# A change to a kernel

A Trainium2 kernel in raw Bass. Each change is traced through the code before it is run; then its result is given, and at the end why.

## The inputs

From the reference program:

~~~python
D_MODEL = 1024
BATCH = 1
SEQ = 1024
DEPTH = 1
N_META = 16
D_CONV = D_MODEL
CONV_WIDTH = 31
HG_HEADS = 8
HG_DK = 128
HG_DV = D_MODEL // HG_HEADS
D_HK = HG_HEADS * HG_DK
D_HV = HG_HEADS * HG_DV
CHUNK = 64
EPS = 1e-6
SPLIT_SIZES = (D_CONV, D_CONV, D_CONV, D_HK, D_HK, D_HV, D_HV, D_MODEL, D_MODEL)
D_IN = D_CONV * 3 + D_HK * 2 + D_HV * 2 + D_MODEL * 2
_first_inputs = first_inputs
_narrow_inputs = first_inputs
LEFT_CHUNKS = 8
BAND = (LEFT_CHUNKS + 1) * CHUNK
ATT_HEAD_DIM = 64
ATT_HEADS = D_MODEL // 128
ATT_WIDTH = ATT_HEADS * ATT_HEAD_DIM
REL_CLIP = 128
CONV_CH = D_MODEL // 4
CONV_K = 3
SG_WIDTH = D_MODEL // 4
SG_GROUPS = 4
SG_GROUP_DIM = SG_WIDTH // SG_GROUPS
SG_BLOCK = 128
GROUP_DIM = 64
MIX_WIDTH = ATT_WIDTH + CONV_CH + SG_WIDTH
N_GROUPS = MIX_WIDTH // GROUP_DIM
IN_WIDTH = 3 * ATT_WIDTH + 3 * CONV_CH + 2 * SG_WIDTH
D_FF = 4 * D_MODEL
_first_inputs_2 = second_inputs
_narrow_inputs_2 = second_inputs
D_MIX = D_MODEL
OFF_Q = 0
def setup_inputs(seed=0):
    out = dict(first_inputs(seed))
    for name, value in second_inputs(seed + 1).items():
        if name != "x":
            out[name + "_2"] = value
    for name, value in third_inputs(seed + 2).items():
        if name != "x":
            out[name + "_3"] = value
    return out
def setup_inputs(seed=0):
    import zlib
    import numpy as np
    out = dict(_drawn_inputs(seed))
    spreads = {}
    factors = {'rel_bias_2': 2.765}
    for name, (base, spread) in spreads.items():
        noise = np.random.default_rng([zlib.crc32(name.encode()), seed]).standard_normal(out[name].shape)
        drawn = base * np.exp(spread * noise) if base else spread * noise
        out[name] = __import__('jax').numpy.asarray(drawn.astype(out[name].dtype))
    for name, factor in factors.items():
        out[name] = (out[name] * factor).astype(out[name].dtype)
    return out
~~~

## The kernel

This version passes the check below. Parts that the changes do not touch are left out, as marked.

~~~python
from contextlib import ExitStack
import numpy as np
import concourse.bass as bass
from concourse import mybir
F = mybir.dt.float32
FR = mybir.dt.float32r
I32 = mybir.dt.int32
ACT = mybir.ActivationFunctionType
ALU = mybir.AluOpType
AX = mybir.AxisListType.X
P = 128
D_MODEL = 1024
T = 1024
KT = 8
META = 16
TM = T + META
TAPS = 31
HIST = TAPS - 1
EPS = 1e-6
LN_EPS = 1e-5
HALVES = (64, 32, 16, 8, 4, 2, 1)
ALPHA = 2.0 ** 0.25
NEG = -1e30
BAND = 640
VECS = {}
# ... lines 26 to 32 left out
NVEC = _n
CONSTS = {}
# ... lines 35 to 40 left out
NCONST = _n
class Lane:
    def __init__(self, eng, sem):
        self.eng, self.sem, self.count, self.seen = eng, sem, 0, {}
    def after(self, *tokens):
        for t in tokens:
            if t is None:
                continue
            if isinstance(t, list):
                self.after(*t)
                continue
            sem, value = t
            if self.seen.get(id(sem), 0) < value:
                self.eng.wait_ge(sem, value)
                self.seen[id(sem)] = value
        return self.eng
    def mark(self, instruction):
        self.count += 1
        instruction.then_inc(self.sem, 1)
        return (self.sem, self.count)
class Port:
    def __init__(self, lane, sem):
        self.lane, self.sem, self.count = lane, sem, 0
    def start(self, out, in_, *tokens):
        if self.count:
            self.lane.after((self.sem, self.count))
        self.lane.after(*tokens)
        self.count += 16
        self.lane.eng.dma_start(out, in_).then_inc(self.sem, 16)
        return (self.sem, self.count)
class Slot:
    def __init__(self, ap):
        self.ap, self.free = ap, []
class Ring:
    def __init__(self, slots):
        self.slots, self.n = slots, 0
    def take(self):
        s = self.slots[self.n % len(self.slots)]
        self.n += 1
        return s
def program(nc, A, stage=99):
    ctx = ExitStack()
    def sem(name):
        return ctx.enter_context(nc.semaphore(name))
    PE = Lane(nc.tensor, sem("pe_done"))
    VE = Lane(nc.vector, sem("dve_done"))
    SE = Lane(nc.scalar, sem("act_done"))
    GP = Lane(nc.gpsimd, sem("pool_done"))
    SP = Lane(nc.sync, sem("sp_done"))
    def sb(name, shape, dt=F, scope=ctx):
        return scope.enter_context(nc.sbuf_tensor(name, shape, dt))
# ... lines 92 to 98 left out
    psum = ctx.enter_context(nc.psum_tensor("psum", [P, 8, 512], F))
    def V(name, i=0, n=1):
        return vec[:, VECS[name][0] + i:VECS[name][0] + i + n]
    def C(name, parts=P):
        a, w = CONSTS[name]
        return cst[0:parts, a:a + w]
    ident, ones = C("ident"), C("ones")
    selA8 = C("selA8").rearrange("p (h m) -> p h m", h=8)
    selB8 = C("selB8", 8).rearrange("p (h m) -> p h m", h=8)
    selA4 = C("selA4").rearrange("p (t m) -> p t m", t=4)
    selB4 = C("selB4", 8).rearrange("p (t m) -> p t m", t=4)
    pairs = Ring([Slot(psum[:, 0:2, :]), Slot(psum[:, 2:4, :])])
    small = Slot(psum[:, 4, :])
    aux = Ring([Slot(psum[:, 5, :]), Slot(psum[:, 6, :]), Slot(psum[:, 7, :])])
    load_port = Ring([Port(SP, sem(f"ld{i}")) for i in range(4)])
    store_port = Ring([Port(SP, sem(f"st{i}")) for i in range(4)])
    w_port = [Port(SP, sem(f"wt{i}")) for i in range(2)]
    stores = []
    def load(out, in_, *tokens):
        return load_port.take().start(out, in_, *tokens)
    def store(out, in_, *tokens):
        t = store_port.take().start(out, in_, *tokens)
        stores.append(t)
        return t
    def act(out, in_, func, *tokens, **kw):
        return SE.mark(SE.after(*tokens).activation(out, in_, func, **kw))
    def tt(out, a, b, op, *tokens, lane=None):
        lane = lane or VE
        return lane.mark(lane.after(*tokens).tensor_tensor(out, a, b, op))
    def ts(out, a, s1, s2, op0, op1, *tokens):
        if s2 is None:
            return VE.mark(VE.after(*tokens).tensor_scalar(out, a, s1, None, op0))
        return VE.mark(VE.after(*tokens).tensor_scalar(out, a, s1, s2, op0, op1))
    def stt(out, a, s, b, op0, op1, *tokens):
        return VE.mark(VE.after(*tokens).scalar_tensor_tensor(out, a, s, b, op0, op1))
    def copy(out, in_, *tokens):
        return VE.mark(VE.after(*tokens).tensor_copy(out, in_))
    def recip(out, in_, *tokens):
        return VE.mark(VE.after(*tokens).reciprocal(out, in_))
    def zero(out, value, *tokens):
        return VE.mark(VE.after(*tokens).memset(out, value))
    def fp(ap):
        return ap.bitcast(F)
    jobs = []
    def pump(n=1):
        for _ in range(n):
            if not jobs:
                return
            try:
                next(jobs[0])
            except StopIteration:
                jobs.pop(0)
    def drain_jobs():
        while jobs:
            pump()
    def finish(job):
        while job in jobs:
            pump()
    NSLAB = A["wts"].shape[0]
    raw_free = [[], []]
# ... lines 159 to 161 left out
    def w_fetch(i):
        if i < NSLAB and i not in raw_got:
            raw_got[i] = w_port[i % 2].start(raw[:, i % 2, :], A["wts"][i], raw_free[i % 2])
    def w_split(i):
        if i < NSLAB and i not in w_got:
            w_fetch(i)
            s = i % 2
            a = act(wh[:, s, :], raw[:, s, :], ACT.Copy, raw_got[i], w_free[s])
            b = tt(wl[:, s, :], raw[:, s, :], fp(wh[:, s, :]), ALU.subtract, a, w_free[s], lane=GP)
            raw_free[s] = [a, b]
            w_got[i] = [a, b]
    slab_no = [0]
    def next_slab():
        i = slab_no[0]
        slab_no[0] += 1
        w_split(i)
        w_fetch(i + 1)
        w_split(i + 1)
        w_fetch(i + 2)
        return i
    h_ready = [[] for _ in range(KT)]
    h_free = [[] for _ in range(KT)]
    def three(i, k):
        s = i % 2
        a, b = wh[:, s, k * 128:(k + 1) * 128], wl[:, s, k * 128:(k + 1) * 128]
        return a, b
    def gemm_fm(meta=False, last=False, src=None, ready=None, nk=KT, koff=0, slab=None, base=0):
        own = slab is None
        i = next_slab() if own else slab
        srch, srcl = src or (hh, hl)
        ready = h_ready if ready is None else ready
        off = META if src is None else 0
        pr = pairs.take()
        PE.after(w_got[i], pr.free)
        if meta:
            PE.after(small.free)
        frees = []
        for k in range(nk):
            PE.after(ready[k])
            a, b = three(i, k + base)
            n = 0
            for w, x in ((a, srch), (b, srch), (a, srcl)):
                first, final = k == 0 and n == 0, k == nk - 1 and n == 2
                for j in range(2):
                    ins = nc.tensor.matmul(pr.ap[:, j, :], w, x[:, k, off + j * 512:off + (j + 1) * 512],
                                           start=first, stop=final)
                if meta:
                    ins = nc.tensor.matmul(small.ap[:, 0:META], w, x[:, k, 0:META], start=first, stop=final)
                n += 1
            if last and k < nk - 1:
                frees.append([PE.mark(ins)])
            if k < nk - 1:
                pump()
        done = PE.mark(ins)
        frees.append([done])
        if own:
            w_free[i % 2] = [done]
        if last:
            for k in range(nk):
                h_free[k] = frees[k]
        pump()
        return pr, done, i
    def gemm_tm(meta=False, last=False):
        i = next_slab()
        pr = pairs.take()
        PE.after(w_got[i], pr.free, *h_ready)
        if meta:
            PE.after(small.free)
        tiles = [(pr.ap[:, t // 4, (t % 4) * 128:(t % 4) * 128 + 128], META + t * 128, 128) for t in range(8)]
        if meta:
            tiles.append((small.ap[0:META, 128:256], 0, META))
        for n, (out, c0, w) in enumerate(tiles):
            for k in range(KT):
                a, b = three(i, k)
                for q, (x, y) in enumerate(((hh, a), (hh, b), (hl, a))):
                    ins = nc.tensor.matmul(out, x[:, k, c0:c0 + w], y, start=(k == 0 and q == 0),
                                           stop=(k == KT - 1 and q == 2))
            if n < 8:
                pump()
        done = PE.mark(ins)
        w_free[i % 2] = [done]
        if last:
            for k in range(KT):
                h_free[k] = [done]
        return pr, done
    def put_h(k, src, *tokens, c0=META, n=T):
        a = act(hh[:, k, c0:c0 + n], src, ACT.Copy, *tokens, h_free[k])
        b = tt(hl[:, k, c0:c0 + n], src, fp(hh[:, k, c0:c0 + n]), ALU.subtract, a, *tokens)
        return [a, b]
    t_vec = load(vec[:, :], A["vec"])
    t_cst = load(cst[:, :], A["cst"])
    for ln in (PE, VE, SE, GP):
        ln.after(t_vec, t_cst)
    def flat(ap):
        return ap.rearrange("p a b -> p (a b)")
    O = B0 = sb("B0", [P, KT, T])
    s0 = ExitStack()
    X0 = sb("X0", [P, KT, TM], F, s0)
    sq0 = sb("sq0", [P, 2, TM], F, s0)
    R0 = sb("R0", [P, TM], F, s0)
    def sums(tiles, sqs, width, lhs=ones, square=True, rows=P, meta=False, tag=None):
        pr = pairs.take()
        PE.after(pr.free)
        if meta:
            PE.after(small.free)
        n = len(tiles)
        for t, (ap, toks) in enumerate(tiles):
            if square:
                q = sqs.take()
                a = act(q.ap[:, 0:width], ap, ACT.Square, toks, q.free)
                src = q.ap
            else:
                a, src = toks, ap
            PE.after(a)
            l = lhs(t) if callable(lhs) else lhs
            off = META if meta else 0
            for j in range(2):
                ins = nc.tensor.matmul(pr.ap[0:rows, j, :], l, src[:, off + j * 512:off + (j + 1) * 512],
                                       start=(t == 0), stop=(t == n - 1))
            if meta:
                ins = nc.tensor.matmul(small.ap[0:rows, 0:META], l, src[:, 0:META],
                                       start=(t == 0), stop=(t == n - 1))
            d = PE.mark(ins)
            if square:
                q.free = [d]
        return pr, d
    tx = [load(X0[:, k, :], A["xin"][k]) for k in range(KT)]
    sqr = Ring([Slot(sq0[:, i, :]) for i in range(2)])
    pr, d = sums([(X0[:, k, :], tx[k]) for k in range(KT)], sqr, TM, meta=True)
    a = act(R0[:, META:TM], flat(pr.ap), ACT.Sqrt, d, scale=1.0 / 1024, bias=EPS)
    b = act(R0[:, 0:META], small.ap[:, 0:META], ACT.Sqrt, d, scale=1.0 / 1024, bias=EPS)
    pr.free, small.free = [a], [b]
    r = recip(R0[:, :], R0[:, :], a, b)
    for k in range(KT):
        c = stt(X0[:, k, :], X0[:, k, :], V("norm_g", k), R0[:, :], ALU.mult, ALU.mult, r, tx[k], d)
# ... lines 297 to 313 left out
    lbv = sb("lbv", [P, 4, 8], F, s1)
    t_mask = load(flat(masks[:, :, :]), A["masks"], s0_done)
    z1 = zero(rmask[:, :], 1.0, s0_done)
    z2 = zero(rmask[:, META:TM].rearrange("p (c t) -> p c t", c=8)[:, :, 0:1], 0.0, z1)
    mx = tt(lbv[:, 0, :], V("lb0", 0, 8), V("lb1", 0, 8), ALU.max, s0_done)
    l0 = tt(lbv[:, 1, :], V("lb0", 0, 8), lbv[:, 0, :], ALU.subtract, mx)
    l1 = tt(lbv[:, 2, :], V("lb1", 0, 8), lbv[:, 0, :], ALU.subtract, mx)
    e0 = act(lbv[:, 1, :], lbv[:, 1, :], ACT.Exp, l0)
    e1 = act(lbv[:, 2, :], lbv[:, 2, :], ACT.Exp, l1)
    l2 = tt(lbv[:, 0, :], lbv[:, 1, :], lbv[:, 2, :], ALU.add, e0, e1)
    l3 = recip(lbv[:, 0, :], lbv[:, 0, :], l2)
    l4 = tt(lbv[:, 1, :], lbv[:, 1, :], lbv[:, 0, :], ALU.mult, l3)
    l5 = ts(lbv[:, 2, :], lbv[:, 1, :], -1.0, 1.0, ALU.mult, ALU.add, l4)
    lb_ready = [l4, l5]
    LB = lbv[:, 1, :]
    OML = lbv[:, 2, :]
    wk = Ring([Slot(work[:, i, :]) for i in range(4)])
    Aslot, kdslot, sslot = Slot(Ab), Slot(kdT), Slot(Sb)
    hd_free = [[], []]
    o_ready = [None] * 8
    A4 = lambda ap: ap.rearrange("p (c t) -> p c t", c=8)
    def half(ap, hs):
        v = ap.rearrange("p (n b) -> p n b", b=2 * hs)
        return v[:, :, 0:hs], v[:, :, hs:2 * hs]
    def hgrn(h, s, tf, tq, tv):
        f, kk, q, v = fb[:, s, :], kb[:, s, :], qb[:, s, :], vb[:, s, :]
        a = ts(f, f, OML[:, h:h + 1], LB[:, h:h + 1], ALU.mult, ALU.add, tf, lb_ready)
        tk = ts(kk, f, -1.0, 1.0, ALU.mult, ALU.add, a, hd_free[s])
        a = ts(f, f, 2.0 ** -63, None, ALU.max, None, a, tk)
        yield
        a = act(f, f, ACT.Ln, a)
        w = wk.take()
        cum = w.ap
        tb = VE.mark(VE.after(a, z2, w.free).tensor_tensor_scan(cum, rmask[:, :], f, 0.0, ALU.mult, ALU.add))
        tb = copy(f, cum, tb)
        w.free = [tb]
        yield
        bx, kx = f[:, META:TM], kk[:, META:TM]
        lastb = A4(bx)[:, :, 127:128]
        te1 = act(ebl[:, s, 0:1], f[:, META - 1:META], ACT.Exp, tb, hd_free[s])
        te2 = act(ebl[:, s, 1:9], lastb.rearrange("p c o -> p (c o)"), ACT.Exp, tb, hd_free[s])
        w = wk.take()
        c1 = tt(A4(w.ap[:, META:TM]), lastb.to_broadcast([P, 8, 128]), A4(bx), ALU.subtract, tb, w.free)
        c2 = tt(w.ap[:, 0:META], f[:, META - 1:META].to_broadcast([P, META]), f[:, 0:META], ALU.subtract,
                tb, w.free)
        e = act(w.ap, w.ap, ACT.Exp, c1, c2)
        kd = tt(w.ap, w.ap, kk, ALU.mult, e, tk)
        yield
        yield
        kfree = []
        for half_ in range(2):
            x = aux.take()
            PE.after(kd, x.free)
            for c in range(4):
                ins = nc.tensor.transpose(x.ap[:, c * 128:(c + 1) * 128],
                                          w.ap[:, META + (4 * half_ + c) * 128:META + (4 * half_ + c + 1) * 128],
                                          ident)
            d = PE.mark(ins)
            g = act(kdT[:, half_ * 512:(half_ + 1) * 512], x.ap, ACT.Copy, d, kdslot.free)
            x.free = [g]
            kfree.append(g)
            yield
        x = aux.take()
        PE.after(x.free)
        d = PE.mark(nc.tensor.transpose(x.ap[0:META, 0:128], w.ap[:, 0:META], ident))
        w.free = [d]
        gm = act(kdm[:, :], x.ap[0:META, 0:128], ACT.Copy, d, kdslot.free)
        x.free = [gm]
        yield
        x = aux.take()
        PE.after(x.free, gm, tv)
        d = PE.mark(nc.tensor.matmul(x.ap[:, 0:128], kdm[:, :], vm[:, s, :], start=True, stop=True))
        ss = copy(Sb[:, 0:128], x.ap[:, 0:128], d, sslot.free)
        x.free = [ss]
        yield
        for g in range(2):
            x = aux.take()
            PE.after(x.free, kfree[g])
            n = 4 if g == 0 else 3
            for c in range(4 * g, 4 * g + n):
                ins = nc.tensor.matmul(x.ap[:, (c % 4) * 128:(c % 4 + 1) * 128], kdT[:, c * 128:(c + 1) * 128],
# ... lines 395 to 402 left out
        kdslot.free = [d]
# ... lines 404 to 470 left out
        w2.free = [d]
        Aslot.free, sslot.free = [d], [d]
# ... lines 473 to 480 left out
        pr.free, small.free = [a], [b]
        tf = [a, b]
        pr, d, _ = gemm_fm()
        tq = act(qb[:, s, :], flat(pr.ap), ACT.Silu, d, hd_free[s])
        pr.free = [tq]
# ... lines 486 to 488 left out
        pr.free, small.free = [a], [b]
# ... lines 490 to 493 left out
    GR = nc.dram_tensor("keep_gr", [KT, P, T], F, kind="Internal").ap()
    GC = nc.dram_tensor("keep_gc", [KT, P, T], F, kind="Internal").ap()
    SZ = nc.dram_tensor("keep_sz", [KT, P, T], F, kind="Internal").ap()
    gr_kept, gc_kept, sz_kept = [None] * 8, [None] * 8, [None] * 8
    def gate_out(buf, dram, m, func):
        pr, d, _ = gemm_fm()
        a = act(buf.ap, flat(pr.ap), func, d, buf.free)
        pr.free = [a]
        t = store(dram[m], buf.ap, a)
        buf.free = [t]
        return t
    gbuf = Ring([Slot(qb[:, 0, :]), Slot(vb[:, 0, :])])
    for g in gbuf.slots:
        g.free = [hd_free[0]]
# ... lines 508 to 521 left out
        q.free = [s1_done]
    pr, d = sums([(O[:, h, :], [o_ready[h]]) for h in range(8)], tr, T, lhs=lambda h: selA8[:, h, :], rows=8)
    a = act(R8[:, :], flat(pr.ap[0:8, :, :]), ACT.Sqrt, d, s1_done, scale=1.0 / 128, bias=EPS)
    pr.free = [a]
# ... lines 526 to 530 left out
        q.free = [za, s1_done]
# ... lines 532 to 537 left out
        pr.free, small.free = [a], [b]
# ... lines 539 to 541 left out
        pr.free, small.free = [a2], [b2]
        t = tt(u.ap[:, HIST - META:], u.ap[:, HIST - META:], w.ap, ALU.mult, a, b, a2, b2)
        w.free = [t]
# ... lines 545 to 547 left out
        u.free = [c]
# ... lines 549 to 552 left out
        pr.free = [a]
# ... lines 554 to 561 left out
        q.free = [t]
        o_ready[m] = t
        sz_kept[m] = gate_out(tr.take(), SZ, m, ACT.Silu)
    def conv_norm():
# ... lines 566 to 593 left out
        R = sg[:, 0, 0:T]
        for j in range(2):
            a = act(R[:, j * 512:(j + 1) * 512], xs[j].ap, ACT.Sqrt, d, sgs[0].free, scale=1.0 / 1024, bias=EPS)
            xs[j].free = [a]
        r = recip(R, R, a)
        yield
        for k in range(8):
            q = tr.take()
            ld = load(q.ap, SZ[k], sz_kept[k], q.free)
            t = tt(Cb[:, k, :], Cb[:, k, :], R, ALU.mult, r, c_ready[k])
            a = act(Cb[:, k, :], Cb[:, k, :], ACT.Silu, t, scale=V("ln_g", k), bias=V("ln_b", k))
            t = tt(Cb[:, k, :], Cb[:, k, :], q.ap, ALU.mult, a, ld)
            q.free = [t]
            c_ready[k] = t
            yield
    jobs.append(conv_norm())
    gb = Ring([Slot(av[:, 0, 0:T]), Slot(av[:, 1, 0:T])])
    gb.slots[0].free, gb.slots[1].free = avs[0].free, avs[1].free
    for m in range(8):
        pr, d, _ = gemm_fm(last=(m == 7))
        buf = gb.take()
        a = act(buf.ap, flat(pr.ap), ACT.Sigmoid, d, buf.free)
        pr.free = [a]
        gc_kept[m] = store(GC[m], buf.ap, a)
        buf.free = [gc_kept[m]]
# ... lines 619 to 621 left out
    M = Cb
    m_ready = [None] * 8
    split_c = [list(t) for t in h_ready]
    gl = Ring([Slot(tmp[:, i, :]) for i in range(3)])
    for a_, b_ in zip(gl.slots, tr.slots):
        a_.free = b_.free
    def fetch(dram, m, kept):
        q = gl.take()
        return q, load(q.ap, dram[m], kept, q.free)
    nxt = fetch(GC, 0, gc_kept[0])
    for m in range(8):
# ... lines 633 to 637 left out
        pr.free, q.free = [t], [t]
# ... lines 639 to 649 left out
        pr.free = [t]
        t = tt(M[:, m, :], M[:, m, :], q.ap, ALU.add, t, m_ready[m])
        q.free = [t]
# ... lines 653 to 655 left out
    class Stats:
        def __init__(self, ring):
            self.banks = [aux.take(), aux.take()]
            self.ring, self.n, self.wait = ring, 0, None
        def add(self, ap, *tokens):
            q = self.ring.take()
            a = act(q.ap, ap, ACT.Square, q.free, *tokens)
            self.flush()
            self.wait = (q, a)
        def flush(self):
# ... lines 666 to 672 left out
            for j in range(2):
                ins = nc.tensor.matmul(self.banks[j].ap, ones, q.ap[:, j * 512:(j + 1) * 512],
                                       start=(self.n == 0), stop=(self.n == 7))
            self.d = PE.mark(ins)
            q.free = [self.d]
            self.n += 1
        def inverse_root(self, R, eps, *tokens):
            self.flush()
            out = []
            for j in range(2):
                r = R[:, j * 512:(j + 1) * 512]
                a = act(r, self.banks[j].ap, ACT.Sqrt, self.d, *tokens, scale=1.0 / 1024, bias=eps)
                self.banks[j].free = [a]
                out.append(recip(r, r, a))
            return out
    X = O
    x_ready = [None] * 8
    st = Stats(Ring([Slot(sg[:, i, 0:T]) for i in range(2)]))
    for q in st.ring.slots:
        q.free = [sgs[0].free, sgs[1].free, c_ready]
    def fetch_x(m):
        q = gl.take()
        return q, load(q.ap, A["xin"][m][:, META:TM], q.free)
    nxt = fetch_x(0)
    for m in range(8):
# ... lines 698 to 702 left out
        pr.free, q.free = [t], [t]
        x_ready[m] = t
        st.add(X[:, m, :], t)
    R = av[:, 0, 0:T]
    r = st.inverse_root(R, EPS, gc_kept)
    st = Stats(st.ring)
    for k in range(8):
        x_ready[k] = stt(X[:, k, :], X[:, k, :], V("final_g", k), R, ALU.mult, ALU.mult, r, x_ready[k])
        st.add(X[:, k, :], x_ready[k])
    if stage == 2:
        for k in range(8):
            store(A["dbg"][k], X[:, k, :], x_ready[k])
        SP.after(*stores)
        return
    XS = nc.dram_tensor("keep_x", [KT, P, T], F, kind="Internal").ap()
    R2 = av[:, 1, 0:T]
    r = st.inverse_root(R2, EPS, gc_kept)
    nr = Ring([Slot(sg[:, 0, 0:T]), Slot(sg[:, 1, 0:T])])
    for q, w in zip(nr.slots, st.ring.slots):
        q.free = w.free
    xs_kept = [None] * 8
    def normed(q, k, name, R, r):
        t = stt(q.ap, X[:, k, :], V(name, k), R, ALU.mult, ALU.mult, r, x_ready[k], q.free)
        h_ready[k] = put_h(k, q.ap, t)
        q.free = list(h_ready[k])
    for k in range(8):
        xs_kept[k] = store(XS[k], X[:, k, :], x_ready[k])
        normed(nr.take(), k, "mix_g", R2, r)
    old = [xs_kept, nr.slots[0].free, nr.slots[1].free, x_ready, r]
    s3.close()
    s2.close()
    aux.slots.append(small)
    s4 = ExitStack()
    qa = sb("qa", [P, 2, T], F, s4)
    ka = sb("ka", [P, 2, T], F, s4)
    va = sb("va", [P, 2, T], F, s4)
    oa = sb("oa", [P, 8, 128], F, s4)
    bias = sb("bias", [P, 2, BAND], F, s4)
    pp = sb("pp", [P, 3, BAND], F, s4)
    pt = sb("pt", [P, 2, BAND], F, s4)
    st2 = sb("st2", [P, 4, 8], F, s4)
    ss2 = sb("ss2", [P, 8], F, s4)
    osq = sb("osq", [P, 8, 64], F, s4)
    zb = sb("zb", [P, T + 2], F, s4)
    gt = sb("gt", [P, 2, T], F, s4)
    vg = sb("vg", [P, 8, 256], F, s4)
    sgw = sb("sgw", [P, 4, 128], F, s4)
    sgc = sb("sgc", [P, 3, 256], F, s4)
    bst = sb("bst", [P, 8, 6], F, s4)
    bag = sb("bag", [P, 8, 2], F, s4)
    R8b = qa[0:8, 0, :]
    MX = B0
    t_sgw = load(flat(sgw[:, :, :]), A["sgw"], old)
    t_sgc = load(flat(sgc[:, :, :]), A["sgc"], old)
    t_ws = tt(sgw[:, :, :], sgw[:, :, :], C("tri").rearrange("p (o t) -> p o t", o=1).to_broadcast([P, 4, 128]),
              ALU.mult, t_sgw)
    zz = zero(zb[:, 0:2], 0.0, old)
    bias_r = Ring([Slot(bias[:, i, :]) for i in range(2)])
    pp_r = Ring([Slot(pp[:, i, :]) for i in range(3)])
    pt_r = Ring([Slot(pt[:, i, :]) for i in range(2)])
    for q in bias_r.slots + pp_r.slots + pt_r.slots:
        q.free = [old]
    S = Slot(psum[:, 4:6, :])
    PT = Slot(psum[:, 6:8, :])
    S.free = [small.free, aux.slots[0].free]
    PT.free = [aux.slots[1].free, aux.slots[2].free]
    qkv_free = [[old], [old]]
    oa_free = [old]
    mx_ready = [None] * 8
    def attention(j, s, tq, tk, tv):
        nonlocal oa_free
        items = [(hh_, i) for hh_ in range(2) for i in range(8)]
        got = {}
        bt = {}
        tb = None
        for n in range(len(items) + 3):
            if n < len(items):
                hh_, i = items[n]
                if i == 0:
                    bq = bias_r.take()
                    bt[hh_] = (bq, load(bq.ap, A["bias"][2 * j + hh_], bq.free))
                bq, tb = bt[hh_]
                nk = min(BAND, 128 * (i + 1))
                k0 = 128 * (i + 1) - nk
                lo = 64 * hh_
                PE.after(S.free, tq, tk)
                sp = flat(S.ap)
                for a0 in range(0, nk, 512):
                    w_ = min(512, nk - a0)
                    ins = nc.tensor.matmul(sp[:, a0:a0 + w_], qa[lo:lo + 64, s, i * 128:(i + 1) * 128],
                                           ka[lo:lo + 64, s, k0 + a0:k0 + a0 + w_], start=True, stop=True)
                d = PE.mark(ins)
                p = pp_r.take()
                c = n % 4
                mx_, nm, rs, ri = (st2[:, c, z:z + 1] for z in range(4))
                t = VE.mark(VE.after(d, tb, p.free).tensor_tensor_reduce(
                    p.ap[:, 0:nk], sp[:, 0:nk], bq.ap[:, BAND - nk:BAND], 1.0, -3.0e38, ALU.add, ALU.max, mx_))
                S.free = [t]
                if i == 7:
                    bq.free = [t]
                t = ts(nm, mx_, -1.0, None, ALU.mult, None, t)
                e = act(p.ap[:, 0:nk], p.ap[:, 0:nk], ACT.Exp, t, bias=nm, accum_out=rs)
                t = recip(ri, rs, e)
                got[n] = [p, nk, k0, ri, e, t, hh_, i]
            m = n - 2
            if 0 <= m < len(items):
                p, nk, k0, ri, e, t, hh_, i = got[m]
                PE.after(PT.free, e)
                px = flat(PT.ap)
                for b_ in range(nk // 128):
                    ins = nc.tensor.transpose(px[:, b_ * 128:(b_ + 1) * 128], p.ap[:, b_ * 128:(b_ + 1) * 128], ident)
                d = PE.mark(ins)
                q = pt_r.take()
                ev = act(q.ap[:, 0:nk], px[:, 0:nk], ACT.Copy, d, q.free)
                p.free = [d]
                PT.free = [ev]
                got[m].append((q, ev))
            m = n - 3
            if 0 <= m < len(items):
                p, nk, k0, ri, e, t, hh_, i, (q, ev) = got.pop(m)
                out = flat(PT.ap)[:, 896:960]
                PE.after(ev, tv, PT.free)
                for b_ in range(nk // 128):
                    kt = k0 // 128 + b_
                    ins = nc.tensor.matmul(out, q.ap[:, b_ * 128:(b_ + 1) * 128],
                                           va[:, s, kt * 128 + 64 * hh_:kt * 128 + 64 * hh_ + 64],
                                           start=(b_ == 0), stop=(b_ == nk // 128 - 1))
                d = PE.mark(ins)
                q.free = [d]
                o = ts(oa[:, i, 64 * hh_:64 * hh_ + 64], out, ri, None, ALU.mult, None, d, t, oa_free)
                PT.free = [o, ev]
                if i == 7:
                    oh = oa[:, :, 64 * hh_:64 * hh_ + 64]
                    t = tt(osq[:, :, :], oh, oh, ALU.mult, o)
                    t = VE.mark(VE.after(t).tensor_reduce(ss2[:, :], osq[:, :, :], AX, ALU.add))
                    a = act(ss2[:, :], ss2[:, :], ACT.Sqrt, t, scale=1.0 / 64, bias=EPS)
                    t = recip(ss2[:, :], ss2[:, :], a)
                    tn = tt(oh, oh, ss2[:, :].rearrange("p (t o) -> p t o", o=1).to_broadcast([P, 8, 64]),
                            ALU.mult, t)
            yield
            if n % 2:
                yield
        qkv_free[s] = [d]
        yield
        PE.after(S.free, tn)
        sp = flat(S.ap)
        for i in range(8):
            ins = nc.tensor.transpose(sp[:, i * 128:(i + 1) * 128], oa[:, i, :], ident)
        d = PE.mark(ins)
        oa_free = [d]
        t = act(MX[:, j, :], sp, ACT.Copy, d, xs_kept[j], scale=V("gg2", j))
        S.free = [t]
        mx_ready[j] = t
    prev = None
    for j in range(4):
        s = j % 2
        pr, d, _ = gemm_fm()
        tq = act(qa[:, s, :], flat(pr.ap), ACT.Copy, d, qkv_free[s], scale=0.125)
        pr.free = [tq]
        pr, d, _ = gemm_fm()
        tk = act(ka[:, s, :], flat(pr.ap), ACT.Copy, d, qkv_free[s])
        pr.free = [tk]
        pr, d = gemm_tm()
        tv = act(va[:, s, :], flat(pr.ap), ACT.Copy, d, qkv_free[s])
        pr.free = [tv]
        if prev is not None:
            finish(prev)
        prev = attention(j, s, tq, tk, tv)
        jobs.append(prev)
    gr_ = Ring([Slot(gt[:, i, :]) for i in range(2)])
    for q in gr_.slots:
        q.free = [old]
    zfree = [zz]
    for m in range(2):
        pr, d, _ = gemm_fm()
        a = act(zb[:, 2:], flat(pr.ap), ACT.Copy, d, zfree)
        pr.free = [a]
        pr, d, _ = gemm_fm()
        z = tt(zb[:, 2:], zb[:, 2:], flat(pr.ap), ALU.mult, d, a)
        pr.free = [z]
        pr, d, _ = gemm_fm()
        q = gr_.take()
        b = act(q.ap, flat(pr.ap), ACT.Copy, d, q.free)
        pr.free = [b]
        y = MX[:, 4 + m, :]
        c = ts(y, zb[:, 0:T], V("cw2", m), None, ALU.mult, None, z, xs_kept[4 + m])
        for w_ in (1, 2):
            c = stt(y, zb[:, w_:w_ + T], V("cw2", 2 * w_ + m), y, ALU.mult, ALU.add, c)
        zfree = [c]
        c = tt(y, y, q.ap, ALU.mult, c, b)
        q.free = [c]
        mx_ready[4 + m] = c
    for m in range(2):
        pr, d, _ = gemm_fm()
        a = act(MX[:, 6 + m, :], flat(pr.ap), ACT.Gelu, d, xs_kept[6 + m])
        pr.free = [a]
        mx_ready[6 + m] = a
    for m in range(2):
        pr, d = gemm_tm(last=(m == 1))
        a = act(vg[:, :, 128 * m:128 * (m + 1)], flat(pr.ap).rearrange("p (t c) -> p t c", t=8), ACT.Gelu, d, old)
        pr.free = [a]
    for i in range(8):
        t = VE.mark(VE.after(a, old).bn_stats(bst[:, i, :], vg[:, i, :]))
    for i in range(8):
        t2 = VE.mark(VE.after(t).bn_aggr(bag[:, i, :], bst[:, i, :]))
    b = act(bag[:, :, 1:2], bag[:, :, 1:2], ACT.Sqrt, t2, scale=1.0, bias=EPS)
    r = recip(bag[:, :, 1:2], bag[:, :, 1:2], b)
    for i in range(8):
        t = ts(vg[:, i, :], vg[:, i, :], bag[:, i, 0:1], bag[:, i, 1:2], ALU.subtract, ALU.mult, r)
    t = tt(vg[:, :, :], vg[:, :, :], sgc[:, 0:1, :].to_broadcast([P, 8, 256]), ALU.mult, t, t_sgc)
    tvg = tt(vg[:, :, :], vg[:, :, :], sgc[:, 1:2, :].to_broadcast([P, 8, 256]), ALU.add, t)
    finish(prev)
    aux2 = Ring([Slot(psum[:, i, :]) for i in range(4, 8)])
    for n, q in enumerate(aux2.slots):
        q.free = [S.free if n < 2 else PT.free]
    for m in range(2):
        for g in range(2):
            x = aux2.take()
            PE.after(x.free, tvg, t_ws)
            for b_ in range(4):
                for w_ in range(2):
                    ins = nc.tensor.matmul(x.ap[64 * w_:64 * w_ + 64, b_ * 128:(b_ + 1) * 128],
                                           vg[:, 4 * g + b_, (2 * m + w_) * 64:(2 * m + w_ + 1) * 64],
                                           sgw[:, 2 * m + w_, :], start=True, stop=True)
            d = PE.mark(ins)
            q = gr_.take()
            u = q.ap[:, 0:512].rearrange("p (b t) -> p b t", b=4)
            t = tt(u, x.ap.rearrange("p (b t) -> p b t", b=4),
                   sgc[:, 2:3, m * 128:(m + 1) * 128].to_broadcast([P, 4, 128]), ALU.add, d, q.free, t_sgc)
            x.free = [t]
            y = MX[:, 6 + m, g * 512:(g + 1) * 512]
            t = tt(y, y, q.ap[:, 0:512], ALU.mult, t, mx_ready[6 + m])
            q.free = [t]
        mx_ready[6 + m] = t
    pr, d = sums([(MX[:, 4 + k, :], [mx_ready[4 + k]]) for k in range(4)], gr_, T,
                 lhs=lambda k: selA4[:, k, :], rows=8)
    a = act(R8b[:, :], flat(pr.ap[0:8, :, :]), ACT.Sqrt, d, qkv_free, scale=1.0 / 64, bias=EPS)
    pr.free = [a]
    r = recip(R8b[:, :], R8b[:, :], a)
    for k in range(4):
        for g in range(2):
            x = aux2.take()
            d = PE.mark(PE.after(x.free, r).matmul(x.ap, selB4[:, k, :], R8b[:, g * 512:(g + 1) * 512],
                                                   start=True, stop=True))
            y = MX[:, 4 + k, g * 512:(g + 1) * 512]
            t = stt(y, y, V("gg2", 4 + k), x.ap, ALU.mult, ALU.mult, d, mx_ready[4 + k])
            x.free = [t]
        mx_ready[4 + k] = t
    for k in range(8):
        h_ready[k] = put_h(k, MX[:, k, :], mx_ready[k])
    split_m = [list(t) for t in h_ready]
    mix_done = [tvg, d, t, mx_ready, split_m, qkv_free, oa_free]
    s4.close()
    aux = aux2
    s5 = ExitStack()
    hdh = sb("hdh", [P, 4, T], FR, s5)
# ... lines 959 to 961 left out
    mean5 = sb("mean5", [P, T], F, s5)[:, :]
    sqr = Ring([Slot(t5[:, i, :]) for i in range(3)])
    tr = Ring([Slot(t5[:, 3 + i, :]) for i in range(3)])
    for q in sqr.slots + tr.slots:
        q.free = [mix_done]
    hd_free4 = [[mix_done] for _ in range(4)]
    hd_ready = [None] * 4
    def fetch_xs(m):
        q = tr.take()
        return q, load(q.ap, XS[m], q.free)
    st = Stats(sqr)
    nxt = fetch_xs(0)
    for m in range(8):
# ... lines 975 to 979 left out
        pr.free, q.free = [t], [t]
        x_ready[m] = t
        st.add(X[:, m, :], t)
    r = st.inverse_root(R5, EPS, mix_done)
    for k in range(8):
        normed(tr.take(), k, "mlp_g2", R5, r)
    def mlp(after_last):
        for g in range(8):
            for k in range(4):
                pr, d, _ = gemm_fm(last=(g == 7 and k == 3))
                q = tr.take()
                a = act(q.ap, flat(pr.ap), ACT.Relu, d, q.free)
                pr.free = [a]
                t = tt(q.ap, q.ap, q.ap, ALU.mult, a)
                a = act(hdh[:, k, :], q.ap, ACT.Copy, t, hd_free4[k])
                b = tt(hdl[:, k, :], q.ap, fp(hdh[:, k, :]), ALU.subtract, a)
                q.free = [b]
                hd_ready[k] = [a, b]
            for m2 in range(4):
                i = next_slab()
                for w_ in range(2):
                    m = 2 * m2 + w_
                    pr, d, _ = gemm_fm(src=(hdh, hdl), ready=hd_ready, nk=4, slab=i, base=4 * w_)
                    x_ready[m] = tt(X[:, m, :], X[:, m, :], flat(pr.ap), ALU.add, d, x_ready[m], *h_ready)
                    pr.free = [x_ready[m]]
# ... lines 1005 to 1009 left out
    st = Stats(sqr)
    mlp(lambda m: st.add(X[:, m, :], x_ready[m]))
    r = st.inverse_root(R5, EPS, *h_ready)
    for k in range(8):
        x_ready[k] = stt(X[:, k, :], X[:, k, :], V("fin_g2", k), R5, ALU.mult, ALU.mult, r, x_ready[k])
# ... lines 1015 to 1022 left out
    split3 = [list(t) for t in h_ready]
    b2_done = [x_ready, split3, hd_free4, r, [q.free for q in tr.slots + sqr.slots]]
    s5.close()
    s6 = ExitStack()
# ... lines 1027 to 1045 left out
    Y = B0
    t_wp = load(flat(wp[:, :, :]), A["w_pool"], b2_done)
    z1 = zero(pre[:, :, 0:3], 0.0, b2_done)
    z2 = zero(v3[:, :, :, 128:129], 1.0, b2_done)
    z3 = zero(shf, 0.0, b2_done)
    z4 = zero(C3[:, 0, :], 0.0, b2_done)
    i_, f_, a_, u_, w_ = row[:, 0, :], row[:, 1, :], pb[0:4, 0, :], pb[0:4, 1, :], h3[0:4, :]
    pr, d, _ = gemm_fm()
    g1 = act(i_, flat(pr.ap[0:4, :, :]), ACT.Copy, d, b2_done)
    g2 = act(f_, flat(pr.ap[32:36, :, :]), ACT.Copy, d, b2_done)
    pr.free = [g1, g2]
    t = ts(i_, i_, V("b_i")[0:4, :], None, ALU.add, None, g1)
    ti = t
    t = ts(f_, f_, V("b_f")[0:4, :], None, ALU.add, None, g2)
    a = act(a_, f_, ACT.Abs, t)
    a = act(a_, a_, ACT.Exp, a, scale=-1.0)
    a = act(a_, a_, ACT.Ln, a, bias=1.0)
    t = ts(f_, f_, 0.0, None, ALU.min, None, t, a)
    t = tt(f_, f_, a_, ALU.subtract, t)
    t1 = zero(w_, 1.0, b2_done)
    t1 = zero(w_.rearrange("p (c t) -> p c t", c=8)[:, :, 0:1], 0.0, t1)
    ta = VE.mark(VE.after(t, t1).tensor_tensor_scan(a_, w_, f_, 0.0, ALU.mult, ALU.add))
# ... lines 1068 to 1086 left out
        ins = nc.tensor.transpose(x.ap[:, 64 + 4 * c:68 + 4 * c], w_[:, c * 128:(c + 1) * 128], ident[0:4, 0:4])
# ... lines 1088 to 1090 left out
    x.free = [t_eT]
# ... lines 1092 to 1095 left out
    y_ready = [None] * 8
    def conv4(src, dst, m, free, dfree, scale=None):
        c = ts(dst, src[:, 0:T], V("cw3", m), None, ALU.mult, None, *free, *dfree)
        for w in range(1, 4):
            c = stt(dst, src[:, w:w + T], V("cw3", 8 * w + m), dst, ALU.mult, ALU.add, c)
        a = act(dst, dst, ACT.Silu, c)
        return c, a
    def mlstm(h, s, tq, tk, tv, to):
        nonlocal Pm_free, kd_free, C_free, h3_free
        q, k, v, o = q3[:, s, :], k3[:, s, :], v3[:, s, :, :], o3[:, s, :]
# ... lines 1106 to 1215 left out
        tq = out[0]
        tk = ts(k3[:, s, :], k3[:, s, :], 128.0 ** -0.5, None, ALU.mult, None, out[1])
        pr, d = gemm_tm()
        tv = act(v3[:, s, :, 0:128], flat(pr.ap).rearrange("p (t c) -> p t c", t=8), ACT.Copy, d, hd3_free[s], z2)
        pr.free = [tv]
        pr, d, _ = gemm_fm()
        to = act(o3[:, s, :], flat(pr.ap), ACT.Sigmoid, d, hd3_free[s])
        pr.free = [to]
# ... lines 1224 to 1229 left out
        q.free = [t_uT, t_eT]
# ... lines 1231 to 1234 left out
        pr.free = [t0]
# ... lines 1236 to 1249 left out
        q.free = [t4, t5_]
# ... lines 1251 to 1276 left out
        q.free = [mix_done]
    hd_free4 = [[mix_done] for _ in range(4)]
    class Sums:
        def __init__(self):
            self.banks = [aux.take(), aux.take()]
            self.n = 0
        def add(self, ap, *tokens):
            if self.n == 0:
                PE.after(self.banks[0].free, self.banks[1].free)
            PE.after(*tokens)
            for j in range(2):
                ins = nc.tensor.matmul(self.banks[j].ap, ones, ap[:, j * 512:(j + 1) * 512],
                                       start=(self.n == 0), stop=(self.n == 7))
            self.n += 1
            self.d = PE.mark(ins)
# ... lines 1292 to 1315 left out
        pr.free, q.free = [x_ready[m]], [x_ready[m]]
# ... lines 1317 to 1320 left out
    def split_x(k):
        h_ready[k] = put_h(k, X[:, k, :], x_ready[k])
        x_ready[k] = ts(X[:, k, :], X[:, k, :], ALPHA, None, ALU.mult, None, h_ready[k])
# ... lines 1324 to 1326 left out
    def summed(m):
        pend.append(m)
        if len(pend) > 1:
            k = pend.pop(0)
            sm2.add(X[:, k, :], x_ready[k])
# ... lines 1332 to 1336 left out
    def cut(w, cols):
        return [w[:, c:c + 128].reshape(8, 128, 128).transpose(1, 0, 2).reshape(128, 1024) for c in cols]
    def mlp(up, down):
        out = []
        for g in range(8):
            out += cut(up, [512 * g + 128 * k for k in range(4)])
            d = down[512 * g:512 * (g + 1)].reshape(4, 128, 4, 2, 128).transpose(2, 1, 3, 0, 4)
            out += [d[m].reshape(128, 1024) for m in range(4)]
        return out
# ... lines 1346 to 1376 left out
    def put(name, a):
        c0, w = CONSTS[name]
        cst[:a.shape[0], c0:c0 + w] = a.reshape(a.shape[0], -1)
# ... lines 1380 to 1406 left out
    def put(name, a):
        c0, w = VECS[name]
        v[:, c0:c0 + w] = a.reshape(w, 128).T
# ... lines 1410 to 1437 left out
    bias = I["rel_bias_2"][0][:, rel]
# ... lines 1439 to 1455 left out
_INS = ("xin", "wts", "vec", "cst", "masks", "bias", "sgw", "sgc", "w_pool")
def kernel(**inputs):
# ... lines 1458 to 1461 left out
    arrays, A = {}, {}
    for name in _INS:
        a = np.ascontiguousarray(laid[name])
        arrays["in_" + name] = a
        A[name] = nc.dram_tensor("in_" + name, a.shape, F, kind="ExternalInput").ap()
    A["out"] = nc.dram_tensor("out_y", [KT, P, T], F, kind="ExternalOutput").ap()
# ... lines 1468 to 1472 left out
~~~

## The check

Each version is built for the chip and then run in the instruction-level simulator with its race detector on. The run must end, and the outputs must be finite and agree with the reference within bounds. A version can fail by a data race, a semaphore race, a deadlock, NaN or inf, wrong values, a read of memory that it has not written, or a refusal by the build. The simulator fills memory that was never written with NaN and refuses most reads of bytes that still belong to an earlier tile. The race detector takes semaphore waits and drains, with what follows from them, as order. Queue order serves between TensorE's matmuls and transposes, except in the row-tile case below; on another engine it does not order a compute instruction's write after an earlier compute instruction's read, whatever the distance. It also counts as data races, when nothing orders them, two engines on one PSUM bank and 32-partition quadrant, reads included; two matmuls from different row tiles of one tiling mode into one bank and quadrant; and two Pool instructions in which different Q7 cores both read or both write the same 16 partitions, the cores being counted from each operand's start partition. A wait on an engine's compute instruction covers its earlier compute instructions. Most reads of SBUF or PSUM bytes last written under another tensor's name are refused, padding included.

## Change 1, to the kernel above

~~~diff
--- before.py
+++ after.py
@@ -774,74 +774,84 @@
         items = [(hh_, i) for hh_ in range(2) for i in range(8)]
         got = {}
         bt = {}
-        tb = None
+        ofree = PT.free
         for n in range(len(items) + 3):
-            if n < len(items):
-                hh_, i = items[n]
-                if i == 0:
-                    bq = bias_r.take()
-                    bt[hh_] = (bq, load(bq.ap, A["bias"][2 * j + hh_], bq.free))
-                bq, tb = bt[hh_]
-                nk = min(BAND, 128 * (i + 1))
-                k0 = 128 * (i + 1) - nk
-                lo = 64 * hh_
-                PE.after(S.free, tq, tk)
-                sp = flat(S.ap)
-                for a0 in range(0, nk, 512):
-                    w_ = min(512, nk - a0)
-                    ins = nc.tensor.matmul(sp[:, a0:a0 + w_], qa[lo:lo + 64, s, i * 128:(i + 1) * 128],
-                                           ka[lo:lo + 64, s, k0 + a0:k0 + a0 + w_], start=True, stop=True)
-                d = PE.mark(ins)
-                p = pp_r.take()
-                c = n % 4
-                mx_, nm, rs, ri = (st2[:, c, z:z + 1] for z in range(4))
-                t = VE.mark(VE.after(d, tb, p.free).tensor_tensor_reduce(
-                    p.ap[:, 0:nk], sp[:, 0:nk], bq.ap[:, BAND - nk:BAND], 1.0, -3.0e38, ALU.add, ALU.max, mx_))
-                S.free = [t]
-                if i == 7:
-                    bq.free = [t]
-                t = ts(nm, mx_, -1.0, None, ALU.mult, None, t)
-                e = act(p.ap[:, 0:nk], p.ap[:, 0:nk], ACT.Exp, t, bias=nm, accum_out=rs)
-                t = recip(ri, rs, e)
-                got[n] = [p, nk, k0, ri, e, t, hh_, i]
-            m = n - 2
-            if 0 <= m < len(items):
-                p, nk, k0, ri, e, t, hh_, i = got[m]
-                PE.after(PT.free, e)
-                px = flat(PT.ap)
-                for b_ in range(nk // 128):
-                    ins = nc.tensor.transpose(px[:, b_ * 128:(b_ + 1) * 128], p.ap[:, b_ * 128:(b_ + 1) * 128], ident)
-                d = PE.mark(ins)
-                q = pt_r.take()
-                ev = act(q.ap[:, 0:nk], px[:, 0:nk], ACT.Copy, d, q.free)
-                p.free = [d]
-                PT.free = [ev]
-                got[m].append((q, ev))
             m = n - 3
-            if 0 <= m < len(items):
-                p, nk, k0, ri, e, t, hh_, i, (q, ev) = got.pop(m)
+            if m >= 0:
+                p, nk, k0, nm, e, r, hh_, i, q, ev = got.pop(m)
                 out = flat(PT.ap)[:, 896:960]
-                PE.after(ev, tv, PT.free)
+                PE.after(ev, tv, ofree)
                 for b_ in range(nk // 128):
                     kt = k0 // 128 + b_
                     ins = nc.tensor.matmul(out, q.ap[:, b_ * 128:(b_ + 1) * 128],
                                            va[:, s, kt * 128 + 64 * hh_:kt * 128 + 64 * hh_ + 64],
                                            start=(b_ == 0), stop=(b_ == nk // 128 - 1))
-                d = PE.mark(ins)
-                q.free = [d]
-                o = ts(oa[:, i, 64 * hh_:64 * hh_ + 64], out, ri, None, ALU.mult, None, d, t, oa_free)
-                PT.free = [o, ev]
-                if i == 7:
-                    oh = oa[:, :, 64 * hh_:64 * hh_ + 64]
-                    t = tt(osq[:, :, :], oh, oh, ALU.mult, o)
-                    t = VE.mark(VE.after(t).tensor_reduce(ss2[:, :], osq[:, :, :], AX, ALU.add))
-                    a = act(ss2[:, :], ss2[:, :], ACT.Sqrt, t, scale=1.0 / 64, bias=EPS)
-                    t = recip(ss2[:, :], ss2[:, :], a)
-                    tn = tt(oh, oh, ss2[:, :].rearrange("p (t o) -> p t o", o=1).to_broadcast([P, 8, 64]),
-                            ALU.mult, t)
-            yield
+                dv = PE.mark(ins)
+                q.free = [dv]
+            if n < len(items):
+                hh2, i2 = items[n]
+                if i2 == 0:
+                    bq = bias_r.take()
+                    bt[hh2] = (bq, load(bq.ap, A["bias"][2 * j + hh2], bq.free))
+                bq, tb = bt[hh2]
+                nk2 = min(BAND, 128 * (i2 + 1))
+                k2 = 128 * (i2 + 1) - nk2
+                lo = 64 * hh2
+                PE.after(S.free, tq, tk)
+                sp = flat(S.ap)
+                for a0 in range(0, nk2, 512):
+                    w_ = min(512, nk2 - a0)
+                    ins = nc.tensor.matmul(sp[:, a0:a0 + w_], qa[lo:lo + 64, s, i2 * 128:(i2 + 1) * 128],
+                                           ka[lo:lo + 64, s, k2 + a0:k2 + a0 + w_], start=True, stop=True)
+                ds = PE.mark(ins)
+            if m >= 0:
+                o = ts(oa[:, i, 64 * hh_:64 * hh_ + 64], out, r[0], None, ALU.mult, None, dv, r[1], oa_free)
+                ofree = [o]
+            if 0 <= n - 1 < len(items):
+                g = got[n - 1]
+                c = (n - 1) % 4
+                g[5] = (st2[:, c, 3:4], recip(st2[:, c, 3:4], st2[:, c, 2:3], g[4]))
+            if n < len(items):
+                p2 = pp_r.take()
+                c = n % 4
+                mx_, nm2, rs = (st2[:, c, z:z + 1] for z in range(3))
+                t = VE.mark(VE.after(ds, tb, p2.free).tensor_tensor_reduce(
+                    p2.ap[:, 0:nk2], sp[:, 0:nk2], bq.ap[:, BAND - nk2:BAND], 1.0, -3.0e38, ALU.add, ALU.max, mx_))
+                S.free = [t]
+                if i2 == 7:
+                    bq.free = [t]
+                t = ts(nm2, mx_, -1.0, None, ALU.mult, None, t)
+                got[n] = [p2, nk2, k2, nm2, None, None, hh2, i2]
             if n % 2:
                 yield
+            if 0 <= n - 2 < len(items):
+                g = got[n - 2]
+                p3, nk3 = g[0], g[1]
+                PE.after(PT.free, g[4])
+                px = flat(PT.ap)
+                for b_ in range(nk3 // 128):
+                    ins = nc.tensor.transpose(px[:, b_ * 128:(b_ + 1) * 128], p3.ap[:, b_ * 128:(b_ + 1) * 128],
+                                              ident)
+                d = PE.mark(ins)
+                q3_ = pt_r.take()
+                ev3 = act(q3_.ap[:, 0:nk3], px[:, 0:nk3], ACT.Copy, d, q3_.free)
+                p3.free = [d]
+                PT.free = [ev3]
+                g += [q3_, ev3]
+            if n < len(items):
+                got[n][4] = act(p2.ap[:, 0:nk2], p2.ap[:, 0:nk2], ACT.Exp, t, bias=nm2, accum_out=rs)
+            if m >= 0 and i == 7:
+                oh = oa[:, :, 64 * hh_:64 * hh_ + 64]
+                t = tt(osq[:, :, :], oh, oh, ALU.mult, o)
+                t = VE.mark(VE.after(t).tensor_reduce(ss2[:, :], osq[:, :, :], AX, ALU.add))
+                a = act(ss2[:, :], ss2[:, :], ACT.Sqrt, t, scale=1.0 / 64, bias=EPS)
+                t = recip(ss2[:, :], ss2[:, :], a)
+                tn = tt(oh, oh, ss2[:, :].rearrange("p (t o) -> p t o", o=1).to_broadcast([P, 8, 64]),
+                        ALU.mult, t)
+            if n < len(items) + 2:
+                yield
+        d = dv
+        PT.free = [PT.free, o]
         qkv_free[s] = [d]
         yield
         PE.after(S.free, tn)
~~~

### Trace

**Step 1. The hunk, in order.**
- `tb = None` becomes `ofree = PT.free`, a new token list for the `out` columns of PT (banks 6 and 7).
- The AV matmuls of item n-3 move to the top of the trip. They wait on `ev, tv, ofree`, write `flat(PT.ap)[:, 896:960]`, and mark `dv`.
- The score matmuls of item n follow, into S (banks 4 and 5), marked `ds`.
- `o` (VectorE, reads `out`) follows and sets `ofree = [o]`. It no longer writes PT.free.
- The reciprocal of item n-1 is deferred by one trip, in `st2` slot (n-1)%4.
- The reduce and the negation of item n come next, on pp_r, bias_r and S.free.
- A yield on odd n moves ahead of the transposes.
- The transposes of item n-2 wait on `PT.free, g[4]`, and the copy-out sets `PT.free = [ev3]`.
- Exp of item n comes after the transposes, then the per-head normalisation at i == 7, then a yield limited by n.
- At the end, `PT.free = [PT.free, o]` and `d = dv`.

**Step 2. List layout and first trips.** Does `got.pop(m)` unpack correctly? `got[n]` starts with 8 entries and `g += [q3_, ev3]` makes 10. The unpack names 10: p, nk, k0, nm, e, r, hh_, i, q, ev. Trip 0 issues scores 0, the reduce, and Exp 0, which fills index 4. Trip 1 sets index 5 from reciprocal 0. Trip 2 transposes item 0. Trip 3 pops item 0, with r set and ev set. On the last trip, n = 18, m = 15 and item 15 received r at n = 16 and ev at n = 17. Each entry is filled before its use.

**Step 3. The small statistics.** Can `st2` slots be overwritten early? Item n uses slot n%4, and item n-4 had it before. Its `o` was issued at trip n-1. The new reciprocal of item n comes at trip n+1 and waits on Exp n. Exp n waits on the negation `t` of item n, a VectorE instruction issued after that `o`, so the read of column 3 is covered. Column 1 is read by Exp n-4 on ScalarE; reciprocal n-4 waited on `g[4]` before the new negation was issued. Column 2 is read by reciprocal n-4, and Exp n waits on `t`, which is later on VectorE. Column 0 was read by negation n-4. Trip n's reduce waits on `ds`, whose matmuls waited on S.free, the reduce of item n-1, which is later than that negation. All four columns are covered.

**Step 4. The pp and pt rings.** pp_r has 3 slots. Item n takes the slot of item n-3, whose transposes ran at trip n-1 and set `p3.free = [d]`. The reduce waits on `p2.free`. pt_r has 2 slots. Item n-2's copy-out at trip n takes the slot of item n-4, whose AV matmuls at trip n-1 set `q.free = [dv]`. `ev3` takes `q3_.free`. Neither ring loses a wait.

**Step 5. Scores in S.** `PE.after(S.free, tq, tk)` waits on the previous reduce before banks 4 and 5 are rewritten, and this also separates item 7 (partitions 0-63 as row tile) from item 8 (64-127) in those banks. The reduce waits on `ds`. The bias slot is freed by the reduce of i2 == 7. This part is ordered.

**Step 6. AV writes against earlier users of PT.** At trip n the AV matmuls write columns 896:960, which lie in bank 7 (columns 512 to 1023). The earlier ScalarE reader is `ev` of item n-3, the most recent copy-out, and it is waited for. The earlier `o` is in `ofree`. AV therefore starts with bank 7 quiet.

**Step 7. Transposes against the current `o`.** What does the removal of `PT.free = [o, ev]` do? In the earlier code the next transposes waited on PT.free, which held the latest `o`. Now PT.free inside the loop holds only `[ev3]`, and `ofree` is waited for only by the AV matmuls of the following trip.

Trip n = 5: the transposes are for item 3, with nk3 = 512. They write columns 0:512, bank 6 only. `o` of item 2 reads bank 7. The banks differ, so there is no conflict.

Trip n = 6: m = 3. The TensorE stream is:
- AV 3 into bank 7, marked `dv`;
- scores 6 into S, after S.free, which is reduce 5;
- transposes of item 4, after `PT.free` (`ev3` of item 3, issued at trip 5) and `g[4]` (Exp 4, issued at trip 4).

n = 6 is even, so no yield comes between. For item 4, nk3 = min(640, 640) = 640, and `range(nk3 // 128)` gives 5. The fifth transpose writes `px[:, 512:640]`, which is bank 7 on all partitions.

The VectorE stream at this trip begins with `o` of item 3, which reads `out`, columns 896:960 of bank 7 on all partitions, after `dv`.

**Step 8. Does any indirect wait order them?** `ev3` of item 3 waits only for transposes and its pt slot, all before `dv` of trip 6. Exp 4 depends on VectorE's negation 4, before this `o`. S.free is reduce 5, also before `o` on VectorE. TensorE's wait on `ofree` at this trip was for the `o` of item 2. No TensorE wait reaches `o` of item 3 before the fifth transpose. In the other direction, `o` waits on `dv`, which precedes the transposes. The two are unordered in both directions.

The columns 512:640 and 896:960 are disjoint, but the Trainium skill's PSUM page says a collision goes by bank and 32-partition quadrant, not by address, and that a TensorE write against a VectorE read raises the error. The check counts it as a race too.

**Step 9. The copy-out.** `ev3` of item 4 reads `px[:, 0:640]`, bank 7 included, on ScalarE after the transposes. It has no wait on `o` either, so a ScalarE read against a VectorE read in bank 7 is a second unordered pair. Items 5, 6 and 7 and the second head's 12 to 15 repeat both.

**Step 10. Remaining places.** `PT.free = [PT.free, o]` protects the next head group and aux2 after the loop, but not the trips inside. The head normalisation reads `oa` after `o` of i = 7, and `tn` still precedes the final transposes. The variable `t` reaches Exp before the i == 7 block rebinds it. No wait refers to an instruction issued later, so no cycle appears. No new buffer or operand kind arises, so space and the build are unaffected.

**Step 11. Weighing.** Values would probably come out right, since the columns are disjoint. The fault on every schedule is the missing wait at trip 6 of the first attention group: the fifth transpose of item 4 and `o` of item 3 in bank 7. The code with hidden lines does not sit between these two instructions. The forecast is a PSUM bank race reported by the detector.

Verdict before the run: it fails with a data race (chance of passing: 4 in 100).

### Result

The version failed with a data race.

~~~text
PsumBankConflict: PSUM bank conflict (core 0): DVE READ(psum) and the earlier PE WRITE(psum) both use PSUM bank 7, partitions 0-31, and nothing orders them: the earlier instruction is PE instruction #7807 and engine DVE is only synchronized with PE instructions through #7800.
Prior Instruction I-12390 :  PE Matmult out=[dt.float32@psum_set+3584:[[4096, 128], [1, 128]]] in=[dt.float32@cst_set:[[2160, 128], [1, 128]], dt.float32@pp_set+1152:[[1920, 128], [1, 128]]] start_tensor_calc=True stop_tensor_calc=True is_transpose=True tile_size=(128, 128) tile_position=(0, 0)  update:S[pe_done]++1
Current Instruction I-12379 : DVE TensorScalarPtr wait:S[pe_done]>=391 out=[dt.float32@oa_set+384:[[1024, 128], [1, 64]]] in=[dt.float32@psum_set+3968:[[4096, 128], [1, 64]], dt.float32@st2_set+27:[[32, 128], [1, 1]]] op0=AluOpType.mult reverse0=False op1=AluOpType.bypass reverse1=False apply_transpose=False is_tensor_scalar_addr=False is_scalar_tensor_tensor=False is_tensor_tensor_scan=False negate_second_output=False  update:S[dve_done]++1
~~~

## Trying a fix

Steps 7 and 8 found it. PE write psum+3584, reading pp+1152, is item 4's fifth transpose; the DVE read psum+3968, with oa+384 and st2+27, is item 3's `o`. Its pe_done>=391 reaches PE #7800, not #7807. The transposes must wait on `ofree`.

~~~diff
--- before.py
+++ after.py
@@ -828,5 +828,5 @@
                 g = got[n - 2]
                 p3, nk3 = g[0], g[1]
-                PE.after(PT.free, g[4])
+                PE.after(PT.free, ofree, g[4])
                 px = flat(PT.ap)
                 for b_ in range(nk3 // 128):
~~~

At trip 6 `ofree` already holds item 3's `o`, so the fifth transpose follows it; the copy-out waits on the transposes and inherits that order. The same line serves every long item and both heads. In trips 0 to 2 `ofree` is the initial PT.free, already safe. `o` waits only on earlier work, so no cycle is added, and no space changes. The rings and `st2` waits recount cleanly; the remaining risk is a later fault that this early race hid. Chance of passing: 93 in 100.

The patched version failed with a data race.

~~~text
PsumBankConflict: PSUM bank conflict (core 0): Activation READ(psum) and the earlier PE WRITE(psum) both use PSUM bank 6, partitions 0-31, and nothing orders them: the earlier instruction is PE instruction #8118 and engine Activation is only synchronized with PE instructions through #8114. Two engines may not access one 2048-byte PSUM bank within the same 32-partition quadrant at the same time, reads included and whether or not their bytes overlap (here partitions 0-127 on PE and 0-127 on Activation): the bank is one single-ported RAM per partition and the hardware does not arbitrate. On trn2 the NEFF runs to completion and NRT reports TRAINIUM_NC_ERROR_TYPE_PSUM_COLLISION (NRT_EXEC_COMPLETED_WITH_ERR, code 1004), a colliding read can return corrupted data and a colliding Activation or DVE write is mostly dropped; measured for every pairing of a PE write, an Activation read or write and a DVE read or write in one block, clean across quadrants and across banks. Order the two with a semaphore wait, or put them on different banks. (neuron-cc's scheduler fences such pairs, in a pass conc
~~~

### A second try, on top of the first

The first fault is gone; another that it hid shows. Recounting from #7807, the second group's `gemm_tm` ends its matmuls at #8114. Its last `pump()` then issues item 13's transposes, #8115 to #8119; #8118 is the fourth and last in bank 6. They take count N for `d`. Only afterwards does `done = PE.mark(ins)` put N+1 on #8114. Since #8114 increments first, pe_done reaches N before the transposes end, and `ev3` reads too early. The change set this off by moving the odd-trip yield before the transposes; earlier that resume issued nothing. The message is cut after this. `gemm_tm` must mark its last matmul before pumping, which keeps counts in queue order for every job; moving one yield would protect only this alignment. `gemm_fm` already marks before it pumps.

~~~diff
--- before.py
+++ after.py
@@ -237,7 +237,8 @@
                     ins = nc.tensor.matmul(out, x[:, k, c0:c0 + w], y, start=(k == 0 and q == 0),
                                            stop=(k == KT - 1 and q == 2))
+            if n == len(tiles) - 1:
+                done = PE.mark(ins)
             if n < 8:
                 pump()
-        done = PE.mark(ins)
         w_free[i % 2] = [done]
         if last:
~~~

Without `meta` the last tile is marked before its pump, so #8114 takes N and the transposes N+1, and `ev3` waits for #8119. With `meta` the ninth tile is still marked after the eighth tile's pump, as before. The number of marks is unchanged and no wait gains a later target, so no cycle arises. Space is untouched. The left-out jobs pumped from `gemm_tm` only get truer counts. What remains is a third hidden race in later trips. Chance of passing: 92 in 100.

The patched version passed the check.

The run confirms the two patches together; the check finds no further hidden fault, and the patched version was not run on a chip. The first try's "the copy-out waits on the transposes" did not hold everywhere: for item 13 of the first attention group, the late mark on #8114 supplied the count that `ev3` waited for. What the second try says of the left-out jobs rests on lines that are not printed; only the passing run supports it. The patches cure both faults. "no wait gains a later target" is false: `ev3` now waits for N+1 instead of N, an instruction already issued, so there is still no cycle. Given up is the overlap of transposes with `o`, also for items with nk3 up to 512, which touch only bank 6.

## Why change 1 failed

Two rules decide the case. First, the check counts two engines in one PSUM bank and quadrant without order as a race. Before the change, `PT.free = [o, ev]`, which the transposes waited for, protected these lines. The Trainium skill's PSUM page says that on a chip such an overlap raises `PSUM_COLLISION` even at disjoint columns, and that colliding reads mostly return wrong data, so a chip run could be harmed too (not run).

Second, a `Lane` token is a count, and it names its instruction only if marks are attached in issue order. In `gemm_tm` without `meta`, `pump()` could issue and mark a job's TensorE work before `done = PE.mark(ins)` marked the older matmul. That matmul then supplied the increment the job's token counted on. The kernel held this slip already. In the second group it was protected by the resume after an odd trip's first yield, which issued nothing; with the moved yield, that resume issues transposes.

The trace in hindsight. The forecast was right about the first failure. Steps 7 and 8 decided it: they name the very pair in the message and show that no TensorE wait reaches that `o`.

Step 11 is false for a chip in "Values would probably come out right, since the columns are disjoint": the PSUM page says disjoint columns of one bank still collide and that colliding reads mostly return wrong data.

The second pair, in step 9 (`ev3` against `o`), holds by the code but no message shows it. In the patched version the transposes wait on `ofree`, and `ev3` waits on the transposes, so that pair is ordered as well.

The trace missed the second fault. Step 1 notes that the odd-trip yield moves ahead of the transposes, but no step asks what a resume then issues inside `gemm_tm`, between its last matmul and that matmul's mark. The first step did not rest on left-out lines, nor did any other that decided the failure.

To carry over. When a change splits one PSUM slot's free list into two for different column ranges, check by bank and 32-partition quadrant which instructions of each user touch the other's bank, at the largest width (here nk = 640, whose fifth block crosses into bank 7). When it moves a yield, check that no caller pumps the job between issuing an instruction and marking it, where the resumed part can mark work on the same engine.
